# A change to a kernel

A Trainium2 kernel in raw Bass. Each change is traced through the code before it is run; then its result is given, and at the end why.

## The inputs

From the reference program:

~~~python
D_MODEL = 1024
BATCH = 1
SEQ = 512
DEPTH = 1
POOL_WINDOWS = (2, 4, 8, 16)
POOL_GROUPS = len(POOL_WINDOWS)
POOL_GROUP_DIM = D_MODEL // 16
POOL_WIDTH = POOL_GROUPS * POOL_GROUP_DIM
ATTN_PATTERNS = ((128, 1), (512, 4), (2048, 16))
N_ATTN_GROUPS = len(ATTN_PATTERNS)
HEAD_DIM = 64
HEADS_PER_GROUP = 4
N_ATTN_HEADS = N_ATTN_GROUPS * HEADS_PER_GROUP
ATTN_WIDTH = N_ATTN_HEADS * HEAD_DIM
ATTN_OUT_WIDTH = HEADS_PER_GROUP * HEAD_DIM
ROPE_THETA = 10000.0
BLOCK = 128
N_BRANCHES = 2
IN_WIDTH = POOL_WIDTH + 3 * ATTN_WIDTH + N_BRANCHES * D_MODEL
D_FF = ((8 * D_MODEL // 3 + 255) // 256) * 256
N_MOD = 9
EPS = 1e-6
DEPTH_2 = 2
N_MIXERS = 2
N_CONV_LAYERS = (DEPTH_2 + N_MIXERS - 1) // N_MIXERS
N_ATTN_LAYERS = DEPTH_2 // N_MIXERS
CONV_WIDTH = 3
N_HEADS = 16
KV_LATENT = 128
N_IDX_HEADS = 8
IDX_DIM = 64
TOPK_MAX = 256
Q_BLOCK = 128
ATTN_IN_WIDTH = N_HEADS * KV_LATENT + KV_LATENT + N_IDX_HEADS * IDX_DIM + IDX_DIM + N_IDX_HEADS
N_BUCKETS = 32
def setup_inputs(seed=0):
    out = dict(first_inputs(seed))
    for name, value in second_inputs(seed + 1).items():
        if name != "x":
            out[name + "_2"] = value
    return out
def setup_inputs(seed=0):
    import zlib
    import numpy as np
    out = dict(_drawn_inputs(seed))
    spreads = {}
    factors = {'g_norm_ffn1': 4.297,
     'g_norm_mix': 4.205,
     'pool_scale': 2.729,
     'g_norm_ffn2': 4.483,
     'kv_norm_g_2': 8.0,
     'kidx_ln_g_2': 8.0,
     'kidx_ln_b_2': 8.0,
     'router_bg_2': 6.78,
     'router_be_2': 8.0}
    for name, (base, spread) in spreads.items():
        noise = np.random.default_rng([zlib.crc32(name.encode()), seed]).standard_normal(out[name].shape)
        drawn = base * np.exp(spread * noise) if base else spread * noise
        out[name] = __import__('jax').numpy.asarray(drawn.astype(out[name].dtype))
    for name, factor in factors.items():
        out[name] = (out[name] * factor).astype(out[name].dtype)
    return out
~~~

## The kernel

This version passes the check below. Parts that the changes do not touch are left out, as marked.

~~~python
from contextlib import ExitStack
import numpy as np
import concourse.bass as bass
from concourse import mybir
F32 = mybir.dt.float32
I32 = mybir.dt.int32
U32 = mybir.dt.uint32
F32R = mybir.dt.float32r
ALU = mybir.AluOpType
ACT = mybir.ActivationFunctionType
AXX = mybir.AxisListType.X
P = 128
SEQ = 512
D = 1024
KT = D // P
# ... lines 16 to 29 left out
IDX_DIM = 64
# ... lines 31 to 91 left out
        for half in range(2):
# ... lines 93 to 105 left out
        self.eng, self.sem, self.n = eng, sem, 0
# ... lines 107 to 111 left out
def build(nc, A, out):
    with ExitStack() as ctx:
# ... lines 114 to 116 left out
        def sem(name):
            if name not in _sems:
                _sems[name] = ctx.enter_context(nc.semaphore(name))
            return _sems[name]
        H = sb("H", [P, KT, SEQ])
        HT = H[:].rearrange("p k s -> p (k s)").rearrange("p (t d) -> p t d", t=TT)
        with nc.sbuf_tensor("U", [P, KT, SEQ], F32) as U:
            pass
        SEL = sb("picked", [P, TT, PAIRS], F32R)
        ROWS = U[:].rearrange("p k s -> p (k s)").rearrange("p (v d) -> p v d", v=4)
        AHEAD = U[:].rearrange("p k s -> p (k s)").rearrange("p (j n) -> p j n", j=2)
        PT4 = U[:].rearrange("p k s -> p (k s)").rearrange("p (g j n) -> p g j n", g=2, j=TT)
# ... lines 129 to 138 left out
        rw = sb("rw", [P, 2, KT, 72])
# ... lines 140 to 146 left out
        MV = lnst[:, 48:56].rearrange("p (t n) -> p t n", t=TT)
        SD, RS, NMR = lnst[:, 56:60], lnst[:, 60:64], lnst[:, 64:70]
        gpart = sb("gpart", [P, 4, KT])
        with nc.sbuf_tensor("arena", [P, 28544], F32) as arena, nc.sbuf_tensor("ring", [P, RING, CHUNK], F32) as ring:
# ... lines 151 to 153 left out
        bank = [ctx.enter_context(nc.psum_tensor(f"bank{i}", [P, 512], F32)) for i in range(8)]
        ident = keep[:, CC["ident"]:CC["ident"] + P]
        causal = keep[:, CC["causal"]:CC["causal"] + P]
        before = keep[:, CC["before"]:CC["before"] + P]
# ... lines 158 to 215 left out
        TB = area(26624, 3, SEQ)
# ... lines 217 to 283 left out
        def turned_banks(j, t):
            return tail_banks(t) if j == 1 else (bank[t], bank[4 + t])
        def tail_banks(t):
            at = (6, 0, 2, 4)[t]
            return bank[at], bank[at + 1]
        def ln_col(j, which, k):
            return col(("ln1_", "ln2_")[j % 2] + which, 8 * (j // 2) + k)
# ... lines 291 to 347 left out
        for j in range(4):
            for which, at in enumerate((1024, 2048, 0)):
# ... lines 350 to 379 left out
        for which in "ab":
            for n, slot in enumerate(slots[which]):
# ... lines 382 to 457 left out
        ATT = dict(mm=16, s=16, max=16, e=16, ri=16, p=16, tp=8, pt=8, pv=16, y=8)
# ... lines 459 to 466 left out
        def _(sp):
# ... lines 468 to 534 left out
            for t in range(TT):
                sp.wait_ge(sem("final"), t + 1)
                sp.dma_start(out[0, P * t:P * t + P], HT[:, t]).then_inc(sem("stored"), 16)
            sp.wait_ge(sem("stored"), 64)
        @block.gpsimd
        def _(pool):
# ... lines 541 to 547 left out
            for l in range(2):
                pool.dma_start(rw[:, l, :, 0:GROUPS], A["router_wg"][l].rearrange("(k p) n -> p k n", p=P))\
                    .then_inc(sem("rows"), 16)
                pool.dma_start(rw[:, l, :, GROUPS:72], A["router_we"][l].rearrange("(k p) n -> p k n", p=P))\
# ... lines 552 to 597 left out
            pool.tensor_tensor(PD, PD, PB[:, :, N], ALU.subtract).then_inc(sem("pool_d"), 1)
            for layer in range(2):
# ... lines 600 to 611 left out
                else:
# ... lines 613 to 627 left out
                    for t in range(TT):
                        st.did(pool.tensor_tensor(HT[:, t], HT[:, t], ROW2, ALU.mult))
# ... lines 630 to 632 left out
                    for t in range(TT):
                        pool.tensor_tensor(HT[:, t], HT[:, t], ROW2, ALU.add).then_inc(sem("resid"), 1)
        @block.scalar
        def _(act):
            st = Steps(act, sem("act_step"))
            A_ = nc.scalar.activation
            act.dma_start(par[:], A["params"]).then_inc(sem("par"), 16)
            act.dma_start(keep[:], A["consts"][:, 0:N_KEEP]).then_inc(sem("keep"), 16)
            def evac(dst, src, s):
                A_(dst, src, ACT.Copy).then_inc(sem(s), 1)
            act.wait_ge(sem("par"), 16)
            A_(csil[:], par[:, PC["c"]:PC["c"] + KT], ACT.Silu).then_inc(sem("csil"), 1)
            act.wait_ge(sem("x_in"), 16)
            for t in range(TT):
                st.did(A_(U[:, 2 * t:2 * t + 2], xtok[:, t].rearrange("p (a b) -> p a b", a=2), ACT.Square,
# ... lines 648 to 651 left out
            def weights_high(i, j=None, more=0):
# ... lines 653 to 658 left out
                A_(buf, ring[:, slots[which][n], 0:nk * cols], ACT.Copy).then_inc(sem("w_high"), 1)
            def tile_high(dst, src):
                A_(dst, src, ACT.Copy).then_inc(sem("t_high"), 1)
            def out_high(name, kts, rhs, dst, ready, norm_no=None):
                n = 2 * -(-kts // 4)
                for q in range(n):
# ... lines 665 to 668 left out
                    if kts > KT or q < n // 2:
# ... lines 670 to 672 left out
                        for k in range(k0, min(k0 + 4, kts)):
                            if q < n // 2:
                                ready(k)
# ... lines 676 to 680 left out
            def squares(i, tiles):
                for k in tiles:
                    act.wait_ge(sem("h"), 8 * (i - 1) + k + 1)
                    A_(U[:, k], H[:, k], ACT.Square).then_inc(sem("squares"), 1)
            def norm(i, shift, split=False):
# ... lines 686 to 688 left out
                A_(small[:, 56:57], epsc[:, 0:1], ACT.Sqrt)
# ... lines 690 to 692 left out
                A_(small[:, 48:52], bank[0][:, 0:4] if i else small[:, 60:64], ACT.Sqrt, scale=1.0 / D,
                   bias=epsc[:, 0:1]).then_inc(sem("root"), 1)
# ... lines 695 to 700 left out
                for k in range(KT):
                    act.wait_ge(sem("normed"), 8 * i + k + 1)
                    if split:
                        A_(UP[0][:, k], U[:, k], ACT.Identity, bias=shift(k)).then_inc(sem("t_high"), 1)
                        continue
                    A_(U[:, k], U[:, k], ACT.Identity, bias=shift(k)).then_inc(sem("u"), 1)
                    if k:
                        act.wait_ge(sem("u"), k)
                        tile_high(UM[0][:, k - 1], U[:, k - 1])
                if i == 1:
                    act.wait_ge(sem("u"), KT)
                    tile_high(UM[0][:, KT - 1], U[:, KT - 1])
            def ffn(i):
                a, silu, base, s0 = sem("ffn_a"), sem("ffn_silu"), FT * i, split_at[f"ffn{i}"]
                def tile(j, r):
                    act.wait_ge(a, j + (base + 1))
                    dst = G[:, j] if isinstance(j, int) else G[:, bass.ds(j, 1)].rearrange("p a s -> p (a s)")
                    A_(dst, bank[2 * (r % 2)][:], ACT.Silu).then_inc(silu, 1)
                weights_high(s0 + 2)
                for j in range(2):
                    tile(j, j)
                weights_high(s0 + 3)
                with act.Fori(0, 3) as it:
                    for r in range(3):
                        more = it * (16 if i else 32)
                        weights_high(s0 + 4 + 2 * r, it * 6 + (base + 2 * r + 2), more)
                        for s in range(2):
                            tile(it * 6 + (2 + 2 * r + s), s)
                        weights_high(s0 + 5 + 2 * r, it * 6 + (base + 2 * r + 4), more)
                weights_high(s0 + 22)
                for j in range(20, 22):
                    tile(j, j)
                def ready(k):
                    act.wait_ge(sem("ffn_g"), base + k + 1)
                    if k == 0:
                        act.wait_ge(sem("ffn_b"), base + FT)
                out_high(f"ffn{i}_out", FT, lambda k: G[:, k], UP, ready, 1 + 2 * i)
            def deviation(j, t):
                act.wait_ge(sem("mv"), 4 * j + t + 1)
                A_(SD[:, t:t + 1], MV[:, t, 1:2], ACT.Sqrt, bias=epsc[:, 1:2]).then_inc(sem("sd"), 1)
# ... lines 741 to 761 stand in the diff
                deviation(j, 0)
# ... lines 763 to 770 stand in the diff
                    if j in (0, 2) and t < 3:
                        rounded_tokens(j, t - 1)
                    if j == 1 and t >= 2:
                        rounded_rows(t - 2)
                if j < 3:
                    lifted(j, 3)
                if j == 1:
# ... lines 778 to 784 stand in the diff
                A_(ONES, ones[:], ACT.Copy).then_inc(sem("moe_ge"), 1)
                act.wait_ge(sem("moe_m"), 2 * l + 1)
                for t in range(TT):
                    A_(RK[:, 96 + 8 * t:104 + 8 * t], LG[:, t, 0:GROUPS], ACT.Exp, bias=RK[:, 64 + t:65 + t],
                       accum_out=RK[:, 68 + t:69 + t]).then_inc(sem("moe_ge"), 1)
                def residual_back(t):
                    act.wait_ge(sem("xt_low"), 4 * l + t + 1)
                    act.wait_ge(sem("resid_tp"), 4 * l + t + 1)
                    for h in range(2):
                        x = A_(HT[:, t, 512 * h:512 * h + 512], bank[RESID_BANKS[t][h]][:], ACT.Copy)
                    x.then_inc(sem("resid"), 1)
                residual_back(0)
                residual_back(1)
                act.wait_ge(sem("moe_m"), 2 * l + 2)
                A_(RK[:, 76:80], RK[:, 72:76], ACT.Exp).then_inc(sem("moe_ge"), 1)
                residual_back(2)
                residual_back(3)
                act.wait_ge(sem("ln_vectors"), 32)
                def gathered(i):
                    for h in range(2):
                        act.wait_ge(sem("turn_g"), i * 2 + (h + 1))
                        evac(XG[:, 512 * h:512 * h + 512], bank[2 + h][:], "turn_xg")
                def rows_low(i):
                    act.wait_ge(sem("turn_xtp"), i * 2 + 1)
                    for k in range(4):
                        x = A_(XW[:, k], bank[2][:, P * k:P * k + P], ACT.Identity, scale=gpart[:, l, k:k + 1],
                               bias=gpart[:, 2 + l, k:k + 1])
                    x.then_inc(sem("turn_xw"), 1)
                def spread_back(i):
                    act.wait_ge(sem("turn_oht"), i + 1)
                    A_(WL, bank[3][:, 0:1], ACT.Copy).then_inc(sem("turn_wl"), 1)
                    evac(OHT, bank[2][:], "turn_back")
                def gate_part(i, p):
                    act.wait_ge(sem("turn_ab"), i * 2 + (p + 1))
                    A_(SA[:, p], bank[p][:, 0:P], ACT.Silu).then_inc(sem("turn_silu"), 1)
# ... lines 820 to 823 left out
                def weighted(i):
                    act.wait_ge(sem("turn_wl"), i + 1)
                    for h in range(2):
                        act.wait_ge(sem("turn_y"), i * 2 + (h + 1))
                        A_(YH[:, h], bank[4 + h][:], ACT.Copy, scale=WL).then_inc(sem("turn_yh"), 1)
# ... lines 829 to 853 left out
            A_(sinT, TB[:, 0], ACT.Sin).then_inc(sem("tables"), 1)
            A_(cosT, TB[:, 1], ACT.Sin).then_inc(sem("tables"), 1)
# ... lines 856 to 874 left out
            for k in range(2):
                act.wait_ge(sem("yp_mm"), k + 1)
                A_(YP[:, k], bank[6 + k][:], ACT.Copy, scale=col("pool_scale", k)).then_inc(sem("yp"), 1)
            def branch_gate(g):
                act.wait_ge(sem("mix_tile"), MIX + g + 1)
                A_(GT[:, g], bank[7][:], ACT.Sigmoid).then_inc(sem("mix_evac"), 1)
            def exponential(p):
                for s in range(2):
                    u = 2 * p + s
                    act.wait_ge(sem("att_max"), u + 1)
                    A_(S1[:, u % 4], S1[:, u % 4], ACT.Exp, bias=small[:, u:u + 1],
                       accum_out=small[:, 16 + u:17 + u]).then_inc(sem("att_e"), 1)
            def scaled(p):
                for s in range(2):
                    u = 2 * p + s
                    act.wait_ge(sem("att_ri"), u + 1)
                    A_(S1[:, u % 4], S1[:, u % 4], ACT.Copy, scale=small[:, 32 + u:33 + u]).then_inc(sem("att_p"), 1)
            def turned(p):
                act.wait_ge(sem("att_tp"), p + 1)
                act.wait_ge(sem("att_pv"), 2 * p)
                for s in range(2):
                    st.did(A_(PT1[:, s, 0:512], bank[4 + s][:], ACT.Copy))
                A_(PT1[:, :, 512:768], bank[6][:].rearrange("p (s n) -> p s n", s=2), ACT.Copy).then_inc(sem("att_pt"), 1)
# ... lines 898 to 923 left out
            def residual(g):
                act.wait_ge(sem("side_tp"), g + 2)
                evac(HT[:, g // 2, 512 * (g % 2):512 * (g % 2) + 512], bank[6 + g % 2][:], "side_out")
# ... lines 927 to 945 left out
            A_(DS[:, 216:224], DS[:, 192:200], ACT.Sqrt).then_inc(sem("sdev"), 1)
# ... lines 947 to 951 left out
            def query(h):
                act.wait_ge(sem("dsa_q"), h + 1)
                A_(Q2[:, h], query_bank(h)[:], ACT.Copy, scale=-LATENT ** -0.5).then_inc(sem("q2"), 1)
# ... lines 955 to 961 left out
            for qb in range(1, TT):
                for h in range(IDX_HEADS):
# ... lines 964 to 966 left out
                    A_(IR[:, m % 2, 0:(qb + 1) * P], bank[m % 4][:, 0:(qb + 1) * P], ACT.Relu,
                       scale=IDX_DIM ** -0.5).then_inc(sem("idx_relu"), 1)
# ... lines 969 to 974 left out
            for i in range(len(units) + 3):
                if i < len(units):
                    n = (units[i][0] + 1) * P
                    act.wait_ge(sem("att_max"), ATT["max"] + i + 1)
                    A_(S2[:, i % 4, 0:n], S2[:, i % 4, 0:n], ACT.Exp, scale=-1.0, bias=DS[:, i:i + 1],
                       accum_out=DS[:, 64 + i:65 + i]).then_inc(sem("att_e"), 1)
                if 0 <= i - 1 < len(units):
# ... lines 982 to 984 left out
                    A_(S2[:, u % 4, 0:n], S2[:, u % 4, 0:n], ACT.Copy, scale=DS[:, 128 + u:129 + u])\
                        .then_inc(sem("att_p"), 1)
                if i >= 3:
                    u = i - 3
                    n = (units[u][0] + 1) * P
                    if u % 2 == 0:
# ... lines 991 to 993 left out
                        A_(probs(u), bank[2][:, 0:n].rearrange("p (j q) -> p j q", q=P), ACT.Copy)\
# ... lines 995 to 1004 left out
        def _(dve):
            st = Steps(dve, sem("dve_step"))
            TSc, STT, TTn = nc.vector.tensor_scalar, nc.vector.scalar_tensor_tensor, nc.vector.tensor_tensor
# ... lines 1008 to 1012 left out
            def ada(n, a, r, more=0, buf=AC):
# ... lines 1014 to 1019 left out
                for k in range(KT):
                    acc = buf[:, r % 2, k % 2]
                    if k < 2:
                        i = TSc(acc, w[:, k], csil[:, k:k + 1], None, ALU.mult)
# ... lines 1024 to 1042 left out
            def modulated_gates(i):
                a = 24 * i
                st.did(TSc(gates[:, 8 * i:8 * i + 8], mod[:, a + 16:a + 24], (0.5, 1.0, 0.5)[i], None, ALU.mult))
            def weights_low(i, j=None):
# ... lines 1047 to 1049 left out
                TTn(ring_low[:, n, 0:nk * cols], ring[:, n, 0:nk * cols], buf.bitcast(F32), ALU.subtract)\
                    .then_inc(sem("w_low"), 1)
            def tile_low(m, pair, at, src):
                dve.wait_ge(sem("t_high"), m + 1)
                TTn(pair[1][:, at], src, pair[0][:, at].bitcast(F32), ALU.subtract).then_inc(sem("t_low"), 1)
            def out_low(name, kts, rhs, pair, first_half, presum=None, idle=None, half_at=None):
                n = 2 * -(-kts // 4)
                m = tiles_at[name]
                for q in range(n):
# ... lines 1059 to 1070 left out
                    if presum is not None and q == min(n // 2 + 2, n - 1):
                        dve.wait_ge(sem("squares"), 8 * presum - 4)
                        st.did(TTn(U[:, 0], U[:, 0], U[:, 1], ALU.add))
                        st.did(TTn(U[:, 2], U[:, 2], U[:, 3], ALU.add))
                        st.wait()
                        TTn(U[:, 0], U[:, 0], U[:, 2], ALU.add).then_inc(sem("presum"), 1)
            def roots(i):
                dve.wait_ge(sem("root"), i + 1)
                seq(nc.vector.reciprocal(small[:, 52:56], small[:, 48:52]))
                for t in range(TT):
                    TSc(diag[:, t], ident, small[:, 52 + t:53 + t], None, ALU.mult).then_inc(sem("diag"), 1)
            def norm(i, gain, parts_of=None, shift=None):
                roots(i)
                dve.wait_ge(sem("rstd"), i + 1)
                def rest(k):
                    dve.wait_ge(sem("t_high"), tiles_at[parts_of] + k + 1)
                    high_part = UP[0][:, k].bitcast(F32)
                    if shift is None:
                        i = TTn(UP[1][:, k], U[:, k], high_part, ALU.subtract)
                    else:
                        i = STT(out=UP[1][:, k], in0=U[:, k], scalar=shift(k), in1=high_part,
                                op0=ALU.add, op1=ALU.subtract)
                    i.then_inc(sem("t_low"), 1)
                for k in range(KT):
                    STT(out=U[:, k], in0=H[:, k], scalar=gain(k), in1=bank[6][:],
# ... lines 1096 to 1138 left out
                        lambda: gated_add(f"ffn{i}_out", 6, 16 * i, 0), 1 + 2 * i, None if i else angles)
            def bank_ready(name, n, half, d):
                if half and d < 3:
                    dve.wait_ge(sem("out_bank"), 3 * OUTS.index(name) + d + 1)
                else:
                    dve.wait_ge(sem(name + "_used"), n * (half + 1))
            def gated_add(name, n, gate, half):
                for d in range(4):
                    k = 4 * half + d
                    bank_ready(name, n, half, d)
                    STT(out=H[:, k], in0=bank[k][:], scalar=gates[:, gate + k:gate + k + 1], in1=H[:, k],
                        op0=ALU.mult, op1=ALU.add).then_inc(sem("h"), 1)
            def deep_add(j, t, half, src):
                n = 4 * j + (4 + t if half else t) + 1
                h = HT[:, t, 512 * half:512 * half + 512]
                STT(out=h, in0=h, scalar=ALPHA, in1=src, op0=ALU.mult, op1=ALU.add).then_inc(sem("ht"), 1)
                dve.wait_ge(sem("ht"), n)
                st.did(nc.vector.bn_stats(BNS[:, t, 6 * half:6 * half + 6], h))
            def moments(j, t):
                st.wait()
                nc.vector.bn_aggr(MV[:, t], BNS[:, t]).then_inc(sem("mv"), 1)
            def normal(j, t):
                dve.wait_ge(sem("sd"), 4 * j + t + 1)
                seq(nc.vector.reciprocal(RS[:, t:t + 1], SD[:, t:t + 1]))
                if j == 1:
# ... lines 1164 to 1176 stand in the diff
                for h in range(2):
                    C = slice(512 * h, 512 * h + 512)
                    st.did(STT(out=HT[:, t, C], in0=tail_banks(t)[h][:], scalar=MV[:, t, 0:1], in1=ROWS[:, 2, C],
                               op0=ALU.subtract, op1=ALU.mult))
                dve.wait_ge(sem("sd"), 4 * j + t + 1)
                seq(nc.vector.reciprocal(RS[:, t:t + 1], SD[:, t:t + 1]))
                STT(out=HT[:, t], in0=HT[:, t], scalar=RS[:, t:t + 1], in1=ROWS[:, 3], op0=ALU.mult, op1=ALU.add)\
                    .then_inc(sem("final"), 1)
            def token_rest(j, t):
                dve.wait_ge(sem("xt"), 2 * j + t + 1)
                TTn(XTL[:, :, P * t:P * t + P], HT[:, t].rearrange("p (k a) -> p k a", k=KT),
# ... lines 1188 to 1206 stand in the diff
                    lifted(j, 3)
            def angles():
                dve.wait_ge(sem("rows"), 16 * 12)
                ang, k1, turn = TB[:, 0], TB[:, 1], TB[:, 2]
                big = 12582912.0
                seq(nc.vector.tensor_copy(ang, posi))
                seq(TSc(ang, ang, invf[:, 0:1], None, ALU.mult))
                seq(TSc(k1, ang, 1.0 / (2 * np.pi), big, ALU.mult, ALU.add))
                seq(TSc(k1, k1, big, None, ALU.subtract))
                c1 = 6.28125
                c2 = float(np.float32(np.round((2 * np.pi - c1) * 2 ** 22) / 2 ** 22))
                c3 = float(2 * np.pi - c1 - c2)
                for c in (c1, c2, c3):
                    seq(STT(out=ang, in0=k1, scalar=-c, in1=ang, op0=ALU.mult, op1=ALU.add))
                top = 3.1415925
                seq(TSc(k1, ang, float(np.pi / 2), None, ALU.add))
                seq(TSc(turn, k1, float(np.pi), float(-2 * np.pi), ALU.is_gt, ALU.mult))
                seq(TTn(k1, k1, turn, ALU.add))
                seq(TSc(k1, k1, top, -top, ALU.min, ALU.max))
                TSc(ang, ang, top, -top, ALU.min, ALU.max).then_inc(sem("angles"), 1)
            st.did(nc.vector.memset(CZ, 0.0))
            st.wait()
            nc.vector.tensor_copy(CZ[:, :, 0:1], csil[:].unsqueeze(2)).then_inc(sem("ada_cz"), 1)
            def vector(v):
# ... lines 1231 to 1246 left out
            for k in range(KT):
                STT(out=U[:, k], in0=H[:, k], scalar=gains[:, k:k + 1], in1=bank[6][:],
# ... lines 1249 to 1253 left out
            for k in range(KT):
                dve.wait_ge(sem("t_high"), tiles_at["ffn0"] + k + 1)
                STT(out=UP[1][:, k], in0=U[:, k], scalar=mod[:, k:k + 1], in1=UP[0][:, k].bitcast(F32),
                    op0=ALU.add, op1=ALU.subtract).then_inc(sem("t_low"), 1)
# ... lines 1258 to 1261 left out
            for k in range(KT):
# ... lines 1263 to 1266 left out
                tile_low(tiles_at["mix"] + k, UM, k, U[:, k])
# ... lines 1268 to 1361 left out
            for d in range(KT):
# ... lines 1363 to 1368 left out
                seq(TSc(cv, cu[:, 0:SEQ], col("conv_k", d), None, ALU.mult))
# ... lines 1370 to 1386 left out
            def moe(l):
# ... lines 1388 to 1412 left out
                st.did(TSc(back, counting[:, 0:8], -1.0, 8.0, ALU.mult, ALU.add))
# ... lines 1414 to 1420 left out
                TSc(negm, best, -1.0, None, ALU.mult).then_inc(sem("moe_m"), 1)
# ... lines 1422 to 1431 left out
                TTn(dif, best2, best1, ALU.subtract).then_inc(sem("moe_m"), 1)
# ... lines 1433 to 1451 left out
                def pick_weights(i):
                    dve.wait_ge(sem("turn_oh"), i + 1)
                    for j, w in enumerate((w0, w1)):
# ... lines 1455 to 1457 left out
                def rows_high(i):
                    dve.wait_ge(sem("turn_xtp"), i * 2 + 2)
                    for k in range(4, KT):
                        x = TSc(XW[:, k], bank[3][:, P * (k - 4):P * (k - 4) + P], gpart[:, l, k:k + 1],
# ... lines 1462 to 1473 left out
                seq(TSc(whole, top4, float(LANES - 1), None, ALU.add))
                seq(TSc(whole, whole, 5, None, ALU.arith_shift_right))
                seq(TSc(turns, whole, 1.0, None, ALU.max))
                seq(nc.vector.tensor_tensor_scan(cum, ones16, turns, 0.0, ALU.mult, ALU.add))
                if l == 0:
                    st.did(nc.vector.tensor_copy(TURNED, cum[:, QUADS - 1:QUADS]))
                    st.did(TSc(plan[:, 0:1], cum[:, QUADS - 1:QUADS], 0.0, None, ALU.add))
                else:
                    seq(TSc(whole, cum, TURNED, None, ALU.add))
                ended = whole if l else cum
                st.did(TSc(plan[:, 1:2], ended[:, QUADS - 1:QUADS], 1.0, None, ALU.subtract))
                seq(TSc(FREED[:, 1:QUADS], ended[:, 0:QUADS - 1], 1.0, None, ALU.subtract))
# ... lines 1486 to 1495 left out
                st.did(TSc(LANDS[:, of_layer], at_quad, 16.0, 16.0 + 16 * QUADS * l, ALU.mult, ALU.add))
                seq(TTn(before_it, since, before_it, ALU.subtract))
                seq(TSc(before_it, before_it, float(EXPERTS * LANES), None, ALU.mult))
# ... lines 1499 to 1501 left out
                def next_picks(i):
                    dve.wait_ge(sem("turn_oht"), i)
                    b = BASE[:, i:i + 1] if isinstance(i, int) else BASE[:, bass.ds(i, 1)]
                    TSc(NOW, PICK, b, None, ALU.subtract).then_inc(sem("turn_now"), 1)
# ... lines 1506 to 1511 left out
                def rest(i):
                    for h in range(2):
                        dve.wait_ge(sem("turn_yh"), i * 2 + (h + 1))
                        STT(out=YL[:, h], in0=bank[4 + h][:], scalar=WL, in1=YH[:, h].bitcast(F32),
                            op0=ALU.mult, op1=ALU.subtract).then_inc(sem("turn_yl"), 1)
                def collect(i, start=False):
# ... lines 1518 to 1520 left out
                    for t in range(TT):
                        if start:
                            dve.wait_ge(sem("resid"), 8 * l + t + 1)
                        for h in range(2):
                            dve.wait_ge(sem("turn_f"), i * 8 + (2 * t + h + 1))
                            H_ = HT[:, t, 512 * h:512 * h + 512]
# ... lines 1527 to 1546 left out
                def settled(t):
                    for h in range(2):
                        dve.wait_ge(sem("turn_f"), n * 8 + (2 * t + h + 1))
                        st.did(nc.vector.bn_stats(BNS[:, t, 6 * h:6 * h + 6], tail_banks(t)[h][:]))
                layer_norm(1 + 2 * l, settled)
                for h in range(2):
                    nc.vector.memset(NMR[:, 4 + h:5 + h], 0.0).then_inc(sem(f"turn_add{h}"), 4)
            moe(0)
            def row_rests(t):
# ... lines 1556 to 1558 left out
                TTn(UQ[1][:, :, C], U[:, :, C], UQ[0][:, :, C].bitcast(F32), ALU.subtract).then_inc(sem("t_low"), 1)
# ... lines 1560 to 1563 left out
            TSc(VB[0:HEADS2, 0:512], bank[4][0:HEADS2, :], -1.0, None, ALU.mult).then_inc(sem("vb"), 1)
            TSc(VB[0:HEADS2, 512:640], bank[5][0:HEADS2, 0:P], -1.0, None, ALU.mult).then_inc(sem("vb"), 1)
# ... lines 1566 to 1576 left out
            seq(TSc(DS[:, 192:196], DS[:, 192:196], 1.0 / LATENT, RMS_EPS, ALU.mult, ALU.add))
            for t in range(TT):
                at = 200 * (t % 2) + LATENT
                st.did(nc.vector.tensor_copy(KI[:, t, 0:64], bank[6 + t // 2][:, at:at + 64]))
                st.did(TSc(W8[:, t], bank[6 + t // 2][:, at + 64:at + 72], IDX_HEADS ** -0.5, None, ALU.mult))
# ... lines 1582 to 1585 left out
            seq(TSc(DS[:, 200:204], DS[:, 200:204], 1.0 / IDX_DIM, None, ALU.mult))
            for t in range(TT):
                st.did(TSc(KI[:, t, 0:64], KI[:, t, 0:64], DS[:, 200 + t:201 + t], None, ALU.subtract))
# ... lines 1589 to 1592 left out
            seq(TSc(DS[:, 196:200], DS[:, 196:200], 1.0 / IDX_DIM, LN_EPS, ALU.mult, ALU.add))
# ... lines 1594 to 1611 left out
            for qb in range(1, TT):
                n = (qb + 1) * P
                acc = SM[:, qb - 1, 0:n]
                for h in range(IDX_HEADS):
                    dve.wait_ge(sem("idx_relu"), m + 1)
                    w = W8[:, qb, h:h + 1]
                    if h == 0:
                        TSc(acc, IR[:, m % 2, 0:n], w, None, ALU.mult).then_inc(sem("idx_acc"), 1)
# ... lines 1620 to 1637 left out
            TSc(CAUSAL[:, 0], causal, -1.0, None, ALU.mult).then_inc(sem("mask"), 1)
            nc.vector.tensor_copy(IDENT[:, 0], ident).then_inc(sem("mask"), 1)
            for qb in range(1, TT):
                n = (qb + 1) * P
                TSc(MASK[:, qb - 1, 0:n], SM[:, qb - 1, 0:n], TAKEN / 2, -NEG, ALU.is_gt, ALU.mult)\
# ... lines 1643 to 1645 left out
            for i in range(len(units) + 8):
                if i < len(units):
# ... lines 1648 to 1650 left out
                    dve.wait_ge(sem("att_mm"), ATT["mm"] + i + 1)
# ... lines 1652 to 1682 left out
        def _(pe):
            mm, tp = nc.tensor.matmul, nc.tensor.transpose
            pe.wait_ge(sem("pool_step"), 1)
            def ada(a, r, at=4, buf=AC, half=None):
# ... lines 1687 to 1689 left out
                for j in range(2):
                    x = mm(bank[at + r % 2][:, P * j:P * j + P], buf[:, (r if half is None else half) % 2, 0, P * j:P * j + P],
                           ones[:], start=True, stop=True)
                x.then_inc(sem("ada_mm"), 1)
            def ada_rows(a):
# ... lines 1695 to 1698 left out
                for half in range(2):
                    for k in range(2):
                        at = 32 * ((2 * half + 2 * a + k) % 4)
                        x = mm(bank[4 + half][at:at + 32, :], CZ[:, 2 * (a % 4) + k], w[:, k, 512 * half:512 * half + 512],
                               start=(a % 4 < 2), stop=(a % 4 > 1))
                x.then_inc(sem("ada_mm"), 1)
            def ada_sums(v):
                for half in range(2):
                    pe.wait_ge(sem("ada_row"), 2 * v + half + 1)
                    for q in range(4):
                        c = 16 * v + 4 * half + q
                        x = mm(bank[7][:, c:c + 1], AROW[:, half, P * q:P * q + P], ones[:, 0:1], start=True, stop=True)
                x.then_inc(sem("ada_sum"), 1)
            def sums(i, k, first_, ready, n):
                pe.wait_ge(sem(ready), n)
                for t in range(TT):
                    x = mm(bank[0][:, t:t + 1], U[:, k, P * t:P * t + P], ones[:, 0:1],
# ... lines 1716 to 1718 left out
            def rstd(i):
                for t in range(TT):
                    pe.wait_ge(sem("diag"), TT * i + t + 1)
                    x = mm(bank[6][:, P * t:P * t + P], ones[:], diag[:, t], start=True, stop=True)
# ... lines 1723 to 1747 left out
            def passes(o, w, cols, x, first_, last_):
                for n, (a, b) in enumerate(((w[0], x[0]), (w[0], x[1]), (w[1], x[0]))):
                    i = mm(o, a[:, cols[0], cols[1]], b,
                           start=first_ and n == 0, stop=last_ and n == 2)
                return i
            def ffn(i):
                a, b, g, base, s0 = sem("ffn_a"), sem("ffn_b"), sem("ffn_g"), FT * i, split_at[f"ffn{i}"]
                def pair(c, r, it):
                    for s in range(2):
# ... lines 1757 to 1760 left out
                        if it is None and r == s == 0:
                            for k in range(KT):
                                pe.wait_ge(sem("t_low"), tiles_at[f"ffn{i}"] + k + 1)
                                for which, sm in enumerate((a, b)):
# ... lines 1765 to 1768 left out
                        for which, sm in enumerate((a, b)) if it is not None or r + s else ():
# ... lines 1770 to 1818 left out
                                sums(norm_no, 4, False, "squares", 8 * norm_no - 3)
            def token_output(name, kts, x, turn, logits):
                i, tl, n = split_at[name], tiles_at[name], kts // 4
                def product(half, c, k, t):
                    q = half * n + c
                    at = out_slot(name, q) + k - 4 * c
                    w = both(i + q)
                    for m, (a, b) in enumerate(((x[0], w[0]), (x[0], w[1]), (x[1], w[0]))):
                        last = mm(bank[4 * half + t][:], a[:, at, P * t:P * t + P], b[:, k - 4 * c, :],
                                  start=(k == m == 0), stop=(k == kts - 1 and m == 2))
                    return last
                def ready(half, c):
                    pe.wait_ge(sem("w_low"), i + half * n + c + 1)
                    pe.wait_ge(sem("t_low"), tl + 4 * c + 4 + (kts if half and kts > KT else 0))
                for half, c in [(0, c) for c in range(n)] + [(1, c) for c in range(n - 2)]:
                    ready(half, c)
                    for k in range(4 * c, 4 * c + 4):
                        for t in range(TT):
                            last = product(half, c, k, t)
                    last.then_inc(sem(name + "_used"), 1)
                for t in range(TT):
                    for c in (n - 2, n - 1):
                        if t == 0:
                            ready(1, c)
                        for k in range(4 * c, 4 * c + 4):
# ... lines 1844 to 1870 stand in the diff
            def rot(r):
                if r == 0:
                    pe.wait_ge(sem("mix_const"), 64)
                pe.wait_ge(sem("mix_evac"), r + 7)
                if r >= 2:
                    pe.wait_ge(sem("rope"), r - 1)
                src = Q[:, r] if r < 6 else K[:, r - 6]
                mm(bank[4 + r % 2][:], rotm, src, start=True, stop=True).then_inc(sem("rot"), 1)
            landed(pe, "a", mix_at[7])
            w = chunk("a", mix_at[7])
            for k in range(KT):
                pe.wait_ge(sem("u"), k + 1)
                for t in range(TT):
                    x = mm(bank[t][:, 0:256], U[:, k, P * t:P * t + P], w[:, k, :], start=(k == 0), stop=(k == KT - 1))
                    if k == KT - 1:
                        x.then_inc(sem("mix_tile"), 1)
                if k < KT - 1:
                    x.then_inc(sem("v_mm"), 1)
            for m in range(4, MIX):
                pe.wait_ge(sem("mix_evac"), m - 3)
                if m < 18:
                    c, j = (m - 4) // 2, m % 2
                    pe.wait_ge(sem("w_low"), split_at["mix"] + c + 1)
                    for k in range(KT):
                        if m == 4:
# ... lines 1896 to 1898 left out
                else:
# ... lines 1900 to 1902 left out
                    for k in range(KT):
                        w = [v[:, at:at + 2, 256 * k:256 * k + 256] for v, at in ((WHM, 1), (ring_low, lo))]
                        for n, (a, b) in enumerate(((UM[0], w[0]), (UM[0], w[1]), (UM[1], w[0]))):
                            x = mm(bank[m % 4][:].rearrange("p (g n) -> p g n", g=2), a[:, k, t:SEQ:CLASSES], b,
# ... lines 1907 to 1914 left out
            for k in range(2):
                mm(bank[6 + k][:], wpool[:, k], PD[:, k], start=True, stop=True).then_inc(sem("yp_mm"), 1)
            def scores(p):
                hp, c = p // CLASSES, p % CLASSES
                pe.wait_ge(sem("att_s"), 2 * p)
                for g in range(3):
                    for s in range(2):
# ... lines 1922 to 1924 left out
                        x = mm(dst, Q[R, 2 * g + hp, c:SEQ:CLASSES], keys, start=True, stop=True)
# ... lines 1926 to 1943 left out
            def values(p):
                hp, c = p // CLASSES, p % CLASSES
                pe.wait_ge(sem("att_pt"), p + 1)
                for j in range(6):
                    v = V[:, 0, j] if j < 4 else V[:, j - 3, c]
                    for s in range(2):
                        h = 2 * hp + s
                        x = mm(bank[4][64 * s:64 * s + 64, 0:P], v[:, 64 * h:64 * h + 64], PT1[:, s, P * j:P * j + P],
# ... lines 1952 to 1972 left out
            for d in range(KT):
# ... lines 1974 to 1977 left out
                for b, y in enumerate((YP, YA)):
                    for k in range(2):
                        x = mm(bank[4 + (2 * d + b) % 4][:], chunk("a", n + b)[:, k, P * d:P * d + P], y[:, k],
# ... lines 1981 to 1986 left out
            def residual(g):
# ... lines 1988 to 1990 left out
                for k in range(4):
                    x = tp(bank[6 + g % 2][:, P * k:P * k + P], U[:, 4 * (g % 2) + k, P * (g // 2):P * (g // 2) + P], ident)
# ... lines 1993 to 2021 left out
            def moe(l):
                def residual_back(t):
                    for h in range(2):
                        for k in range(4):
                            x = tp(bank[RESID_BANKS[t][h]][:, P * k:P * k + P], U[:, 4 * h + k, P * t:P * t + P], ident)
# ... lines 2027 to 2031 left out
                for t in range(TT):
                    for j in range(t + 1):
                        mm(bank[5][:, 64 * t:64 * t + 64], BEFORE if j == t else ONES, EA[:, j],
                           start=(j == 0), stop=(j == t))
                for j in range(TT):
                    x = mm(bank[5][:, 256:320], ONES, EA[:, j], start=(j == 0), stop=(j == 3))
# ... lines 2038 to 2041 left out
                def gather(i):
# ... lines 2043 to 2045 left out
                    for h in range(2):
                        for t in range(TT):
                            mm(bank[2 + h][:], OH[:, t], XTH[:, t, 512 * h:512 * h + 512], start=(t == 0), stop=False)
                            x = mm(bank[2 + h][:].rearrange("p (k a) -> p k a", k=4), OH[:, t],
# ... lines 2050 to 2057 left out
                def back(i):
# ... lines 2059 to 2061 left out
                    for t in range(TT):
                        x = mm(bank[3][:, 0:1], WS[:, t], ones[:, 0:1], start=(t == 0), stop=(t == TT - 1))
                    x.then_inc(sem("turn_oht"), 1)
                def up(i, p, landed16):
# ... lines 2066 to 2068 left out
                    for k in range(KT):
                        for e in range(2):
                            for f in range(2):
                                c0 = D_EXP * k + f
                                lanes_at = LANES * (2 * e + f)
                                x = mm(bank[p][lanes_at:lanes_at + LANES, 0:2 * P].rearrange("p (w n) -> p w n", w=2),
# ... lines 2075 to 2078 left out
                def turn(i):
                    for p in range(2):
                        pe.wait_ge(sem("turn_h"), i * 2 + (p + 1))
                        tp(bank[p][:, 256:384], HB[:, p], ident).then_inc(sem("turn_tp"), 1)
                def down(i, landed16):
# ... lines 2084 to 2088 left out
                    for h in range(2):
                        for f in range(2):
                            for e in range(QUAD):
                                x = mm(bank[4 + h][LANES * e:LANES * e + LANES, :],
# ... lines 2093 to 2095 left out
                def scatter(i, t, h, at):
                    for j, part in enumerate((YH, YL)):
                        x = mm(bank[at][:], OHT[:, P * t:P * t + P], part[:, h], start=(j == 0), stop=(j == 1))
# ... lines 2099 to 2105 left out
                def one_turn(i, landed16):
                    hidden_rows(i, landed16)
                    gather(i + 1)
                    turn(i)
# ... lines 2110 to 2133 left out
                def residual_in(t):
                    for h in range(2):
                        mm(tail_banks(t)[h][:], ident, HT[:, t, 512 * h:512 * h + 512], start=True, stop=False)
                def last_scatter(t, h):
                    for j, part in enumerate((YH, YL)):
                        x = mm(tail_banks(t)[h][:], OHT[:, P * t:P * t + P], part[:, h], start=False, stop=(j == 1))
# ... lines 2140 to 2142 left out
                up(n, 0, landed)
                back(n)
                for h in range(2):
                    pe.wait_ge(sem(f"turn_add{h}"), n * 4)
                residual_in(0)
                pe.wait_ge(sem("turn_back"), n + 1)
                residual_in(2)
                up(n, 1, landed)
                turn(n)
                pe.wait_ge(sem("turn_ht"), n * 2 + 2)
                residual_in(1)
                down(n, landed)
                for t in range(TT):
                    if t == 3:
                        residual_in(3)
                    for h in range(2):
                        if t == 0:
                            pe.wait_ge(sem("turn_yl"), n * 2 + (h + 1))
                        last_scatter(t, h)
                if l == 0:
                    turn_tokens(1, 0)
                    for t in range(1, TT):
                        turn_tokens(1, t)
                        latent(t - 1)
                    latent(3)
# ... lines 2168 to 2175 stand in the diff
                           start=(k == 0), stop=(k == KT - 1))
                x.then_inc(sem("kv_mm"), 1)
            moe(0)
            pe.wait_ge(sem("bias_dma"), 32)
            mm(bank[4][0:HEADS2, :], RB[0:BUCKETS], BKT[0:BUCKETS, 0:512], start=True, stop=True)
            mm(bank[5][0:HEADS2, 0:P], RB[0:BUCKETS], BKT[0:BUCKETS, 512:640], start=True, stop=True)\
                .then_inc(sem("vb_mm"), 1)
            for t in range(TT):
                pe.wait_ge(sem("t_high"), tiles_at["dsa_q"] + t + 1)
            for c in range(2):
                i = split_at["dsa_qi"] + c
                w = both(i)
                for n in range(2):
                    pe.wait_ge(*((sem("w_high"), i + 1), (sem("w_low"), i + 1))[n])
                    for j in range(2):
                        for k in range(KT):
                            mm(bank[2 * c + j][:], w[n][:, k, P * j:P * j + P], UQ[0][:, k], start=(k == n == 0), stop=False)
            for t in range(TT):
                pe.wait_ge(sem("t_low"), tiles_at["dsa_q"] + t + 1)
            for b in range(4):
                w = both(split_at["dsa_qi"] + b // 2)[0]
                for k in range(KT):
                    x = mm(bank[b][:], w[:, k, P * (b % 2):P * (b % 2) + P], UQ[1][:, k], start=False, stop=(k == KT - 1))
                x.then_inc(sem("qi_mm"), 1)
            i = split_at["dsa_q"]
# ... lines 2201 to 2203 left out
            for j in range(2):
                for k in range(KT):
                    for n in range(2):
                        mm(query_bank(j)[:], w[n][:, k, P * j:P * j + P], UQ[0][:, k], start=(k == n == 0), stop=False)
            for j in range(2):
                for k in range(KT):
                    x = mm(query_bank(j)[:], w[0][:, k, P * j:P * j + P], UQ[1][:, k], start=False, stop=(k == KT - 1))
# ... lines 2211 to 2223 left out
            for qb in range(1, TT):
                for h in range(IDX_HEADS):
# ... lines 2226 to 2231 left out
                    mm(bank[m % 4][:, 0:n], QI[R, h // 2, P * qb:P * qb + P], KIT[R, 0:n], start=True, stop=True)\
# ... lines 2233 to 2244 left out
            def logits(u):
                qb, h = units[u]
                n = (qb + 1) * P
                if u >= 2:
                    pe.wait_ge(sem("att_max"), ATT["max"] + u - 1)
                mm(bank[u % 2][:, 0:n], Q2[:, h, qb * P:qb * P + P], CKVT[:, 0:n], start=True, stop=False)
                mm(bank[u % 2][:, 0:n], IDENT[:, 0], MASK[:, qb - 1, 0:n] if qb else CAUSAL[:, 0], start=False, stop=True)\
                    .then_inc(sem("att_mm"), 1)
# ... lines 2253 to 2260 left out
            for i in range(len(units) + 7):
                if i < len(units):
                    logits(i)
# ... lines 2264 to 2272 left out
                if i >= 7 and g < 16 and j <= units[4 * g][0]:
# ... lines 2274 to 2279 left out
                    x = mm(bank[4 + g % 2][:], CKV[:, j], PT4[:, g % 2, j], start=(j == 0), stop=(j == qb))
# ... lines 2281 to 2315 left out
~~~

## The check

Each version is built for the chip and then run in the instruction-level simulator with its race detector on. The run must end, and the outputs must be finite and agree with the reference within bounds. A version can fail by a data race, a semaphore race, a deadlock, NaN or inf, wrong values, a read of memory that it has not written, or a refusal by the build. The simulator fills memory that was never written with NaN and refuses most reads of bytes that still belong to an earlier tile.

## Change 1, to the kernel above

~~~diff
--- before.py
+++ after.py
@@ -741,21 +741,19 @@
             def lifted(j, t):
                 act.wait_ge(sem("lt"), 8 * j + 2 * t + 1)
                 for k in range(4):
-                    x = A_(U[:, k, P * t:P * t + P], turned_banks(j, t)[0][:, P * k:P * k + P], ACT.Identity,
-                           scale=ln_col(j, "g", k), bias=ln_col(j, "b", k))
-                x.then_inc(sem("u_low"), 1)
+                    A_(U[:, k, P * t:P * t + P], turned_banks(j, t)[0][:, P * k:P * k + P], ACT.Identity,
+                       scale=ln_col(j, "g", k), bias=ln_col(j, "b", k)).then_inc(sem("u_low"), 1)
             def rounded_tokens(j, t):
-                act.wait_ge(sem("xn"), 4 * j + t + 1)
+                act.wait_ge(sem("xn"), 8 * j + 2 * t + 2)
                 evac(XTH[:, t], HT[:, t], "xt")
             def normal(t):
                 act.wait_ge(sem("nmr"), t + 1)
                 for h in range(2):
-                    x = A_(HT[:, t, 512 * h:512 * h + 512], tail_banks(t)[h][:], ACT.Identity, scale=RS[:, t:t + 1],
-                           bias=NMR[:, t:t + 1])
-                x.then_inc(sem("xn"), 1)
+                    A_(HT[:, t, 512 * h:512 * h + 512], tail_banks(t)[h][:], ACT.Identity, scale=RS[:, t:t + 1],
+                       bias=NMR[:, t:t + 1]).then_inc(sem("xn"), 1)
             def rounded_rows(t):
-                act.wait_ge(sem("u_high"), 4 + t + 1)
-                act.wait_ge(sem("u_low"), 4 + t + 1)
+                act.wait_ge(sem("u_high"), 16 + 4 * t + 4)
+                act.wait_ge(sem("u_low"), 16 + 4 * t + 4)
                 A_(UQ[0][:, :, P * t:P * t + P], U[:, :, P * t:P * t + P], ACT.Copy).then_inc(sem("t_high"), 1)
             def layer_norm(j):
                 A_(small[:, 56:57], epsc[:, 1:2], ACT.Sqrt)
@@ -763,8 +761,12 @@
                 if j == 1:
                     normal(0)
                 for t in range(1, TT):
+                    hurried = j in (0, 2) and t == 3
+                    if hurried:
+                        lifted(j, 2)
+                        rounded_tokens(j, 2)
                     deviation(j, t)
-                    if j < 3:
+                    if j < 3 and not hurried:
                         lifted(j, t - 1)
                     if j == 1:
                         normal(t)
@@ -778,7 +780,6 @@
                     rounded_rows(2)
                     rounded_rows(3)
                 if j in (0, 2):
-                    rounded_tokens(j, 2)
                     rounded_tokens(j, 3)
             def moe(l):
                 A_(BEFORE, before, ACT.Copy).then_inc(sem("moe_ge"), 1)
@@ -1164,13 +1165,14 @@
                     STT(out=NMR[:, t:t + 1], in0=MV[:, t, 0:1], scalar=-1.0, in1=RS[:, t:t + 1], op0=ALU.mult,
                         op1=ALU.mult).then_inc(sem("nmr"), 1)
                     return
-                TSc(HT[:, t], HT[:, t], MV[:, t, 0:1], RS[:, t:t + 1], ALU.subtract, ALU.mult).then_inc(sem("xn"), 1)
+                for h in range(2):
+                    x = HT[:, t, 512 * h:512 * h + 512]
+                    TSc(x, x, MV[:, t, 0:1], RS[:, t:t + 1], ALU.subtract, ALU.mult).then_inc(sem("xn"), 1)
             def lifted(j, t):
                 dve.wait_ge(sem("lt"), 8 * j + 2 * t + 2)
                 for k in range(4):
-                    x = TSc(U[:, 4 + k, P * t:P * t + P], turned_banks(j, t)[1][:, P * k:P * k + P],
-                            ln_col(j, "g", 4 + k), ln_col(j, "b", 4 + k), ALU.mult, ALU.add)
-                x.then_inc(sem("u_high"), 1)
+                    TSc(U[:, 4 + k, P * t:P * t + P], turned_banks(j, t)[1][:, P * k:P * k + P],
+                        ln_col(j, "g", 4 + k), ln_col(j, "b", 4 + k), ALU.mult, ALU.add).then_inc(sem("u_high"), 1)
             def stored(j, t):
                 if t == 0:
                     dve.wait_ge(sem("ln_vectors"), 96)
@@ -1188,19 +1190,18 @@
                     XTH[:, t].rearrange("p (k a) -> p k a", k=KT).bitcast(F32), ALU.subtract).then_inc(sem("xt_low"), 1)
             def layer_norm(j, second_half):
                 for t in range(TT):
+                    hurried = j in (0, 2) and t == 3
+                    if hurried:
+                        lifted(j, 2)
                     second_half(t)
                     moments(j, t)
                     if j == 3:
                         dve.wait_ge(sem("mv"), 4 * j + t + 1)
                         stored(j, t)
                         continue
-                    hurried = j in (0, 2) and t == 3
-                    if hurried:
-                        normal(j, t)
-                    if t:
+                    if t and not hurried:
                         lifted(j, t - 1)
-                    if not hurried:
-                        normal(j, t)
+                    normal(j, t)
                     if j in (0, 2) and t in (1, 2):
                         token_rest(j, t - 1)
                 if j < 3:
@@ -1844,27 +1845,30 @@
                             last = product(1, c, k, t)
                         if t == TT - 1:
                             last.then_inc(sem(name + "_used"), 1)
+                            if c == n - 2:
+                                turn(2)
                     if t < TT - 1:
                         last.then_inc(sem("out_bank"), 1)
-                    if t >= 1:
-                        turn(t - 1)
-                    if t >= 2:
-                        logits(t - 2)
+                        if t:
+                            turn(t - 1)
+                        if t == 2:
+                            logits(0)
+                logits(1)
+                logits(2)
                 turn(3)
-                logits(2)
                 logits(3)
             def turn_tokens(j, t):
-                pe.wait_ge(sem("xn"), 4 * j + t + 1)
                 for h in range(2):
+                    pe.wait_ge(sem("xn"), 8 * j + 2 * t + h + 1)
                     for k in range(4):
                         x = tp(turned_banks(j, t)[h][:, P * k:P * k + P], HT[:, t, P * (4 * h + k):P * (4 * h + k) + P], ident)
                     x.then_inc(sem("lt"), 1)
             def logits_of(l, t):
-                pe.wait_ge(sem("u_low"), 8 * l + t + 1)
-                pe.wait_ge(sem("u_high"), 8 * l + t + 1)
-                for k in range(KT):
-                    x = mm(bank[0][:, 72 * t:72 * t + 72], U[:, k, P * t:P * t + P], rw[:, l, k],
-                           start=(k == 0), stop=(k == KT - 1))
+                for k in range(4):
+                    for half, ready in enumerate(("u_low", "u_high")):
+                        pe.wait_ge(sem(ready), 32 * l + 4 * t + k + 1)
+                        x = mm(bank[0][:, 72 * t:72 * t + 72], U[:, 4 * half + k, P * t:P * t + P], rw[:, l, 4 * half + k],
+                               start=(k == half == 0), stop=(k == 3 and half == 1))
                 x.then_inc(sem("moe_logits"), 1)
             ffn(0)
             norm(1)
@@ -2168,8 +2172,8 @@
             def latent(t):
                 if t == 0:
                     landed(pe, "b", 0)
-                pe.wait_ge(sem("u_low"), 4 + t + 1)
-                pe.wait_ge(sem("u_high"), 4 + t + 1)
+                pe.wait_ge(sem("u_low"), 16 + 4 * t + 4)
+                pe.wait_ge(sem("u_high"), 16 + 4 * t + 4)
                 at = 200 * (t % 2)
                 for k in range(KT):
                     x = mm(bank[6 + t // 2][:, at:at + 200], U[:, k, P * t:P * t + P], chunk("b", 0)[:, k],
~~~

### Trace

1. The hunks, in order.
 - ACT `lifted`: each of four activations increments `u_low`. It reads `turned_banks(j, t)[0]` and writes U tiles 0 to 3.
 - ACT `rounded_tokens`, `normal`, `rounded_rows`: `xn` counts two per token tile; `u_low` and `u_high` count four.
 - ACT `layer_norm`: for j 0 and 2 at t = 3, `lifted(j, 2)` and `rounded_tokens(j, 2)` come before `deviation(j, 3)`. The later `rounded_tokens(j, 2)` goes.
 - DVE `normal`: two half-width `TSc` on HT. DVE `lifted`: four increments of `u_high`.
 - DVE `layer_norm`: `lifted(j, 2)` comes before `second_half(3)`.
 - PE `token_output`: `turn(2)` sits after chunk n-2 of t = 3; the logits order changes.
 - PE `turn_tokens`: waits on `xn` per half. PE `logits_of`: waits per k and interleaves the halves, in bank 0.
 - PE `latent`: new counts.

2. Do the `xn` counts agree? For j = 0, DVE adds 2 per tile, giving 8. For j = 1, ACT adds 2 per tile, reaching 16. For j = 2, DVE reaches 24. The waits are `8 * j + 2 * t + h + 1`: j=0,t=0 gives 1 and 2; j=1,t=2 gives 13 and 14; j=2,t=3 gives 23 and 24. `rounded_tokens` waits `8 * j + 2 * t + 2`, both halves. These agree.

3. `u_low` and `u_high`: `lifted` runs for j = 0, 1, 2 and adds 16 each time. Logits l = 0 wait 1 to 16; l = 1 waits from 33 to 48, since j = 2 begins at 32. `latent` and `rounded_rows` wait `16 + 4 * t + 4`: 20, 24, 28, 32. These agree. Each semaphore has one incrementing engine, and the Trainium skill's PSUM page states that the ScalarE and VectorE queues are strict FIFO. Waits in left-out lines cannot be checked.

4. Does DVE `normal` still read settled scalars? `seq(nc.vector.reciprocal(RS...))` precedes it, and `sd` follows `mv`. The halves cover columns 0:512 and 512:1024 of HT and each works in place on itself. `turn_tokens` for h reads columns 512h to 512h+512, exactly the half that increment h covers. Closed.

5. Can the new order deadlock at j = 0?
 - PE t = 0 raises `out_bank`. t = 1 raises it, then `turn(0)` waits `xn` 2, which DVE raises after `out_bank` 1 and `sd` 1.
 - PE t = 2 raises `out_bank`, then `turn(1)` waits `xn` 4. DVE at t = 1 needs `out_bank` 2, `lt` 2 from `turn(0)` and `sd` 2. ACT raises `sd` 2 before its own `lifted(0, 0)`. All are available.
 - `logits(0)` needs `u_low` and `u_high` 1 to 4, both fed by `turn(0)`.
 - PE t = 3 runs chunk n-2, then `turn(2)` waits `xn` 6. DVE at t = 2 has `out_bank` 3 already, and `lt` 4 from `turn(1)`. ACT's `deviation(0, 2)` follows `lifted(0, 0)` and `rounded_tokens(0, 0)`, both satisfied.
 - DVE at t = 3 runs `lifted(0, 2)` on `lt` 6, then `second_half(3)` on the final `_used`. ACT waits `lt` 5 and `xn` 6, both done. PE needs nothing from tile 3 before its last product.
 - Then `logits(1)`, `logits(2)`, and `turn(3)` on `xn` 8, which needs only `sd` 4. No cycle. The `_used` total is n + (n-2) + 2 = 2n, as `bank_ready` asks.

6. Is `turn(2)` in the middle of an accumulation harmful? It writes banks 2 and 6. The open second-half group for t = 3 is in bank 7. Its `xn` waits put the transposes after DVE has used banks 2 and 6 for tile 2. A different bank has its own zero region. Closed.

7. Earlier writes to U and XTH. DVE and ACT `lifted(j, 2)` write columns 256:384 of U tiles while PE finishes t = 3, whose stationary slices are `a[:, at, P * t:P * t + P]`, columns 384:512. Even an operand held in U in that layout would not be hit. `rounded_tokens(j, 2)` writes `XTH[:, 2]` before the last product has ended; where XTH lies against the product operands is in left-out lines, so nothing is concluded there.

8. `token_rest(j, 1)` still follows `rounded_tokens(j, 1)` through `xt`. ACT does rounded 0, 1, 2, 3 in order, so `xt` retains its order. Closed.

9. `logits_of`, t = 0. Its output is `bank[0][:, 72 * t:72 * t + 72]`, columns 0:72 of bank 0. `turned_banks(0, 0)` is `(bank[t], bank[4 + t])`, so ACT's `lifted(0, 0)` reads bank 0: k = 0 reads columns 0:128, k = 1 reads 128:256, k = 2 reads 256:384, k = 3 reads 384:512. Formerly PE waited for the increment on the last of these reads. Now PE waits `u_low >= 1`, then writes. Does anything place ACT's reads for k = 1, 2, 3 before the first matmul? The `u_low >= 1` wait covers only k = 0. The byte ranges are disjoint, but all 128 partitions of the same bank are involved.

10. Is there an indirect order? Before `logits(0)`, PE waited in `turn(1)` for `xn` 3 and 4. Those come from DVE `normal(0, 1)`, which has seen `sd` 2. ACT raises `sd` 2 in `deviation(0, 1)`, which stands before `lifted(0, 0)` in ACT's stream. `lt` 2 and `u_high` concern PE and DVE only. DVE sees `xt` in `token_rest(j, 0)` only at its t = 1 trip after `normal(j, 1)`, so `xn` 4 does not carry it. The `w_low` and `t_low` waits of t = 2 were met earlier, at t = 0. Therefore nothing orders ACT's bank 0 reads for k = 1 to 3 before PE's first write. The Trainium skill's PSUM page says that a TensorE write and a ScalarE read on one bank and quadrant collide even at disjoint columns, and asks for semaphores guarding the bank.

11. How likely is actual overlap in time? ACT's four short reads follow `turn(0)` and `deviation(1)`, while PE still does two chunks of t = 2, 24 matmuls with 512 columns. In time the reads probably finish first. The ordering fault stands on the semaphores, while a purely timed check might not meet it. The same pattern recurs at j = 2 with `u_low >= 33`. For t = 1 to 3, `lifted` reads banks 1 to 3, so the logits in bank 0 do not meet those reads.

12. `latent` for t = 0 writes bank 6, which `tail_banks(0)` gives to ACT's `lifted(1, 0)`. There the wait is 20, all four reads, so that place is guarded.

13. Weighing: counts and progress hold. The single fault on the printed lines is the unordered PE write to bank 0 against ACT's reads in `lifted(0, 0)`. A detector that works by ordering and by bank would meet it at the first `logits(0)`. The main doubt is whether byte-disjoint accesses that are far apart in time are flagged. The forecast is a PSUM bank conflict, with a pass as the close alternative.

Verdict before the run: it fails with a data race (chance of passing: 45 in 100).

### Result

The version failed with a data race.

~~~text
PsumBankConflict: PSUM bank conflict (core 0): PE WRITE(bank0) and the earlier Activation READ(bank0) both use PSUM bank 0, partitions 0-31, and nothing orders them: the earlier instruction is Activation instruction #462 and engine PE is only synchronized with Activation instructions through #459.
Prior Instruction I-1867 : ACT Activation out=[dt.float32@U_set+1536:[[4096, 128], [1, 128]]] in=[dt.float32@bank0_set+384:[[512, 128], [1, 128]], dt.float32@par_set+157:[[202, 128], [1, 1]], dt.float32@par_set+141:[[202, 128], [1, 1]], 0] func=ActivationFunctionType.Identity  update:S[u_low]++1
Current Instruction I-11204 :  PE Matmult wait:S[u_low]>=1 out=[dt.float32@bank0_set:[[512, 128], [1, 72]]] in=[dt.float32@rw_set:[[1152, 128], [1, 72]], dt.float32@U_set:[[4096, 128], [1, 128]]] start_tensor_calc=True stop_tensor_calc=False tile_size=(128, 128) tile_position=(0, 0) 
~~~

## Trying a fix

Steps 9 and 10 found this fault. Activation #462 is `lifted(0, 0)` at k = 3, reading bank0+384; `S[u_low]>=1` synchronizes PE only through #459, k = 0. The first `logits_of` matmul must wait for all four reads; at j = 2 the same slip recurs.

~~~diff
--- before.py
+++ after.py
@@ -1865,4 +1865,6 @@
                     x.then_inc(sem("lt"), 1)
             def logits_of(l, t):
+                if t == 0:
+                    pe.wait_ge(sem("u_low"), 32 * l + 4)
                 for k in range(4):
                     for half, ready in enumerate(("u_low", "u_high")):
~~~

Counts 4 and 36 are the last increments of `lifted(0, 0)` and `lifted(2, 0)`, so all ACT reads of bank 0 precede the first logits write in both layers. Those increments need only the transposes of `turn(0)` and an already supplied deviation, so no cycle arises. Later tiles keep their waits per k. The main risk is a second conflict in left-out lines, such as the earlier write of `XTH[:, 2]` against a product operand. Chance of passing: 85 in 100.

The patched version passed the check.

The pass confirms that holding the first logits matmul until all four ACT reads of bank 0 are done cures the fault in the simulator; the patched version was not run on a chip. It gives up the per-k `u_low` start at t = 0, an overlap the shared bank does not allow there. The `u_high` waits and the later tiles keep theirs. The one wait also mends l = 1, which no run tested alone. The `XTH[:, 2]` risk rested on left-out lines.

## Why change 1 failed

The deciding rule is in the message and on the Trainium skill's PSUM page: two engines on one bank and quadrant conflict even at disjoint columns. Before the change, one `u_low` increment followed the fourth activation, so the old wait covered every read of the bank. By that page, overlap on a chip raises `PSUM_COLLISION` and can give wrong reads; whether these overlap in time is not run.

The trace in hindsight. The forecast was right, and by the real cause. Steps 9 and 10 decided it and hold.

Step 5 is false in "`turn(3)` on `xn` 8, which needs only `sd` 4": DVE must also pass `lifted(0, 2)` on `lt` 6, `second_half(3)` and the reciprocal. Its no-cycle finding stands.

Step 11's "In time the reads probably finish first" was a guess. The result settles the doubt in steps 11 and 13: the checker flags byte-disjoint accesses by two engines on one PSUM bank and quadrant that lack an order. Steps 3 and 7 left points open on omitted lines; the pass of the patched version shows no simulator fault there.

To carry over: when one increment after a group of PSUM reads is split into one per read, check any consumer on another engine that writes the same bank and quadrant: its first write there must be ordered after the last of those reads of that bank and quadrant, even if its columns are disjoint.
